# A change to a kernel

A Trainium2 kernel in Tile for eight cores. Each change is traced through the code before it is run; then its result is given, and at the end why.

## The inputs

From the reference program:

~~~python
D_MODEL = 1024
BATCH = 1
SEQ = 1024
DEPTH = 1
MEM_LEN = 256
MIX_WIDTH = D_MODEL
GDN_HEADS = 4
GDN_HEAD_DIM = 128
GDN_WIDTH = GDN_HEADS * GDN_HEAD_DIM
CFM_WIDTH = MIX_WIDTH - GDN_WIDTH
GDN_SHORT_CONV = 4
CHUNK = 64
CFM_KERNEL = 31
XATTN_HEADS = 4
XATTN_HEAD_DIM = D_MODEL // XATTN_HEADS
D_FF = 2816
FFN_CONV = 3
EPS = 1e-6
IN_COLS = 4 * GDN_WIDTH + 2 * GDN_HEADS + 2 * CFM_WIDTH
kernel_name = "hybrid_gdn_conformer_xattn_convffn"
_drawn_inputs = setup_float32
def setup_float32(seed: int = 0) -> dict:
    key = jax.random.key(0)
    ks = jax.random.split(key, 24)
    f32 = jnp.float32
    def nrm(k, shape, scale):
        return jax.random.normal(k, shape, f32) * scale
    x = nrm(ks[0], (BATCH, SEQ, D_MODEL), 1.0)
    mem = nrm(ks[1], (BATCH, MEM_LEN, D_MODEL), 1.0)
    norm_g = 1.0 + nrm(ks[2], (DEPTH, 6, D_MODEL), 0.05)
    w_in = nrm(ks[3], (DEPTH, D_MODEL, IN_COLS), D_MODEL ** -0.5)
    gdn_conv_w = nrm(ks[4], (DEPTH, GDN_SHORT_CONV, 3 * GDN_WIDTH), GDN_SHORT_CONV ** -0.5)
    gdn_a_log = jnp.log(jax.random.uniform(ks[5], (DEPTH, GDN_HEADS), f32, 1.0, 16.0))
    dt = jnp.exp(jax.random.uniform(ks[6], (DEPTH, GDN_HEADS), f32,
                                    math.log(1e-3), math.log(1e-1)))
    gdn_dt_bias = dt + jnp.log(-jnp.expm1(-dt))
    gdn_norm_g = 1.0 + nrm(ks[7], (DEPTH, GDN_HEAD_DIM), 0.05)
    cfm_dw_w = nrm(ks[8], (DEPTH, CFM_KERNEL, CFM_WIDTH), CFM_KERNEL ** -0.5)
    cfm_dw_b = nrm(ks[9], (DEPTH, CFM_WIDTH), 0.02)
    cfm_ln_g = 1.0 + nrm(ks[10], (DEPTH, CFM_WIDTH), 0.05)
    cfm_ln_b = nrm(ks[11], (DEPTH, CFM_WIDTH), 0.02)
    w_out = nrm(ks[12], (DEPTH, MIX_WIDTH, D_MODEL), MIX_WIDTH ** -0.5)
    mem_norm_g = 1.0 + nrm(ks[13], (DEPTH, D_MODEL), 0.05)
    xa_w_q = nrm(ks[14], (DEPTH, D_MODEL, D_MODEL), D_MODEL ** -0.5)
    xa_w_kv = nrm(ks[15], (DEPTH, D_MODEL, 2 * D_MODEL), D_MODEL ** -0.5)
    xa_w_o = nrm(ks[16], (DEPTH, D_MODEL, D_MODEL), D_MODEL ** -0.5)
    ffn_w_up = nrm(ks[17], (DEPTH, D_MODEL, 2 * D_FF), D_MODEL ** -0.5)
    ffn_conv_w = nrm(ks[18], (DEPTH, FFN_CONV, 2 * D_FF), FFN_CONV ** -0.5)
    ffn_conv_b = nrm(ks[19], (DEPTH, 2 * D_FF), 0.02)
    ffn_w_down = nrm(ks[20], (DEPTH, D_FF, D_MODEL), D_FF ** -0.5)
    return {"x": x, "mem": mem, "norm_g": norm_g, "w_in": w_in, "gdn_conv_w": gdn_conv_w,
            "gdn_a_log": gdn_a_log, "gdn_dt_bias": gdn_dt_bias, "gdn_norm_g": gdn_norm_g,
            "cfm_dw_w": cfm_dw_w, "cfm_dw_b": cfm_dw_b, "cfm_ln_g": cfm_ln_g, "cfm_ln_b": cfm_ln_b,
            "w_out": w_out, "mem_norm_g": mem_norm_g, "xa_w_q": xa_w_q, "xa_w_kv": xa_w_kv,
            "xa_w_o": xa_w_o, "ffn_w_up": ffn_w_up, "ffn_conv_w": ffn_conv_w,
            "ffn_conv_b": ffn_conv_b, "ffn_w_down": ffn_w_down}
def setup_float32(seed=0):
    import zlib
    import numpy as np
    out = dict(_drawn_inputs(seed))
    spreads = {}
    factors = {'cfm_ln_b': 4.841, 'ffn_conv_b': 4.067}
    for name, (base, spread) in spreads.items():
        noise = np.random.default_rng([zlib.crc32(name.encode()), seed]).standard_normal(out[name].shape)
        drawn = base * np.exp(spread * noise) if base else spread * noise
        out[name] = __import__('jax').numpy.asarray(drawn.astype(out[name].dtype))
    for name, factor in factors.items():
        out[name] = (out[name] * factor).astype(out[name].dtype)
    return out
def setup_inputs():
    return {k: jnp.asarray(v).astype(jnp.bfloat16) for k, v in setup_float32(0).items()}
~~~

## The kernel

This version passes the check below.

~~~python
import ml_dtypes
import numpy as np
import concourse.bass as bass
from concourse import mybir
AF = mybir.ActivationFunctionType
ALU = mybir.AluOpType
AX = mybir.AxisListType
BF = mybir.dt.bfloat16
F32 = mybir.dt.float32
G8 = [list(range(8))]
EPS = 1e-6
NEG = -30000.0
def input_shard_spec():
    return {}
def _const_bf():
    i = np.arange(128)
    blocks = [np.eye(128)]
    blocks.append(np.where(i[None, :] >= i[:, None], 0.0, NEG))
    for lv in range(7):
        s = 1 << lv
        same = (i[:, None] // (2 * s)) == (i[None, :] // (2 * s))
        lower = ((i[None, :] // s) % 2 == 1) & ((i[:, None] // s) % 2 == 0)
        m = (same & lower).astype(np.float64)
        blocks.append(-m if lv == 0 else m)
    return np.concatenate(blocks, axis=1).astype(ml_dtypes.bfloat16)
def _const_f32():
    i = np.arange(128)
    return np.concatenate([np.eye(128), (i[:, None] <= i[None, :]) * 1.0], axis=1).astype(np.float32)
def _const_core():
    t = np.zeros((8, 128, 2), np.float32)
    for c in range(8):
        t[c, :, 0] = 1.0 if c >= 4 else 0.0
        t[c, :, 1] = 1.0 if c >= 1 else 0.0
    return t
def kernel(tc, ins, outs):
    nc = tc.nc
    x = ins["x"][0]
    mem = ins["mem"][0]
    ng = ins["norm_g"][0]
    w_in = ins["w_in"][0].rearrange("(k p) c -> p k c", p=128)
    out = outs[0][0]
    pid_s = nc.sync.partition_id()
    hd_s = nc.sync.snap(pid_s % 4)
    hf_s = nc.sync.snap(pid_s // 4)
    pid_v = nc.vector.partition_id()
    hd_v = nc.vector.snap(pid_v % 4)
    hf_v = nc.vector.snap(pid_v // 4)
    prev_v = nc.vector.snap((pid_v + 7) % 8)
    V, S, P, T = nc.vector, nc.scalar, nc.gpsimd, nc.tensor
    D = nc.sync.dma_start
    DA = nc.scalar.dma_start
    import contextlib
    es = contextlib.ExitStack()
    with es:
        cst = es.enter_context(tc.sbuf_pool(name="cst", bufs=1))
        mid = es.enter_context(tc.sbuf_pool(name="mid", bufs=1))
        wp = es.enter_context(tc.sbuf_pool(name="wp", bufs=1))
        pP = es.enter_context(tc.psum_pool(name="pP", bufs=2))
        pC = es.enter_context(tc.psum_pool(name="pC", bufs=2))
        pN = es.enter_context(tc.psum_pool(name="pN", bufs=1))
        pS = es.enter_context(tc.psum_pool(name="pS", bufs=1))
        pF = es.enter_context(tc.psum_pool(name="pF", bufs=2))
        def mkps(pool, tag):
            def f(dt=F32):
                n = (512 if dt == F32 else 1024)
                return pool.tile([128, n], dt, name="ps" + tag, tag=tag)
            return f
        psP, psC, psN, psS, psF = mkps(pP, "P"), mkps(pC, "C"), mkps(pN, "N"), mkps(pS, "S"), mkps(pF, "F")
        s_send = mid.tile([128, 128], BF, name="s_send")
        s_recv = mid.tile([128, 8, 128], BF, name="s_recv")
        o_send = mid.tile([128, 8, 128], BF, name="o_send")
        o_recv = mid.tile([128, 8, 128], BF, name="o_recv")
        kv_send = mid.tile([128, 512], BF, name="kv_send")
        kv_all = mid.tile([128, 8, 512], BF, name="kv_all")
        hl_send = mid.tile([128, 16], BF, name="hl_send")
        hl_recv = mid.tile([128, 8, 16], BF, name="hl_recv")
        cctx = tc.collective(
            replica_groups=G8,
            shared_outs=[s_recv[:], o_recv[:], kv_all[:], hl_recv[:]],
            sems=4,
        )
        cc = cctx.__enter__()
        sem_s, sem_o, sem_kv, sem_hl = cc.sems
        cb = cst.tile([128, 9 * 128], BF, name="cb")
        cf = cst.tile([128, 256], F32, name="cf")
        cm = cst.tile([128, 2], F32, name="cm")
        cbd = nc.inline_tensor(_const_bf(), name="cbd")
        cfd = nc.inline_tensor(_const_f32(), name="cfd")
        cmd = nc.inline_tensor(_const_core(), name="cmd")
        ident = cb[:, 0:128]
        identf = cf[:, 0:128]
        Uf = cf[:, 128:256]
        dgc2 = wp.tile([128, 2, 31, 128], BF, name="dgc2", tag="C")
        w_q = wp.tile([128, 8, 1024], BF, name="w_q", tag="B")
        w_out = wp.tile([128, 8, 1024], BF, name="w_out", tag="A")
        epool = tc.sbuf_pool(name="early", bufs=1)
        ep = epool.__enter__()
        w_cfm = ep.tile([128, 8, 1024], BF, name="w_cfm")
        w_a = ep.tile([128, 8, 512], BF, name="w_a")
        w_ab = ep.tile([128, 8, 8], BF, name="w_ab")
        xt = [ep.tile([128, 1024], BF, name=f"xt{n}", tag="xt", bufs=4) for n in range(4)]
        xh = ep.tile([32, 1024], BF, name="xh")
        rows1 = ep.tile([124, 128], BF, name="rows1")
        rows2 = ep.tile([12, 128], BF, name="rows2")
        rowsg = ep.tile([8, 128], BF, name="rowsg")
        rows2b = ep.tile([37, 128], BF, name="rows2b")
        rows3 = ep.tile([88, 128], BF, name="rows3")
        rows4 = ep.tile([88, 128], BF, name="rows4")
        memt = [ep.tile([128, 1024], BF, name=f"memt{m}", tag="xt", bufs=4) for m in range(2)]
        w_kv = ep.tile([128, 8, 256], BF, name="w_kv")
        dt_b = ep.tile([128, 8], BF, name="dt_b")
        wa_v = w_in[:, :, 0:2048].rearrange("p k (b c) -> p k b c", b=4)
        wa_t = w_a[:].rearrange("p k (b c) -> p k b c", b=4)
        def load_wa(k0, k1, b0, b1):
            for b in range(b0, b1):
                D(out=wa_t[:, k0:k1, b, :], in_=wa_v[:, k0:k1, b, bass.ds(hd_s * 128, 128)])
        warm = cst.tile([128, 1], F32, name="warm")
        V.memset(warm[:], 0.0)
        DA(out=cb[:, 0:128], in_=cbd[:, 0:128])
        S.activation(warm[:], warm[:], AF.Tanh)
        D(out=xt[0][:], in_=x[bass.ds(hf_s * 512, 128), :])
        D(out=cm[:], in_=cmd[bass.ds(pid_s, 1)].rearrange("a p f -> (a p) f"))
        D(out=xh[:], in_=x[bass.ds(hf_s * 480, 32), :])
        DA(out=rowsg[:], in_=ng[0].rearrange("(a p) -> a p", p=128))
        DA(out=w_ab[:], in_=w_in[:, :, 2048:2056])
        for n in range(1, 4):
            D(out=xt[n][:], in_=x[bass.ds(hf_s * 512 + 128 * n, 128), :])
        load_wa(0, 8, 1, 2)
        load_wa(0, 8, 0, 1)
        src = ins["gdn_conv_w"][0].rearrange("t (b c) -> t b c", b=3)
        for t in range(3):
            D(out=rows2[4 * t:4 * t + 4, :], in_=src[:, t, bass.ds(hd_s * 128, 128)])
        load_wa(0, 8, 2, 3)
        D(out=dt_b[:, 0:4], in_=ins["gdn_a_log"][0:1, :].to_broadcast([128, 4]))
        D(out=dt_b[:, 4:8], in_=ins["gdn_dt_bias"][0:1, :].to_broadcast([128, 4]))
        D(out=cf[:], in_=cfd[:, :])
        D(out=cb[:, 128:], in_=cbd[:, 128:])
        D(out=rows1[:], in_=ins["cfm_dw_w"][0].rearrange("t (b p) -> (t b) p", p=128))
        for kk in range(4):
            D(out=w_cfm[:, 2 * kk:2 * kk + 2, :], in_=w_in[:, 2 * kk:2 * kk + 2, 2056:3080])
        load_wa(0, 8, 3, 4)
        D(out=rows2b[0:4, :], in_=ins["cfm_dw_b"][0].rearrange("(a p) -> a p", p=128))
        D(out=rows2b[4:8, :], in_=ins["cfm_ln_g"][0].rearrange("(a p) -> a p", p=128))
        D(out=rows2b[8:12, :], in_=ins["cfm_ln_b"][0].rearrange("(a p) -> a p", p=128))
        D(out=rows2b[12:20, :], in_=ng[2].rearrange("(a p) -> a p", p=128))
        D(out=rows2b[20:28, :], in_=ng[4].rearrange("(a p) -> a p", p=128))
        D(out=rows2b[28:36, :], in_=ins["mem_norm_g"][0].rearrange("(a p) -> a p", p=128))
        D(out=rows2b[36:37, :], in_=ins["gdn_norm_g"][0:1, :])
        for m in range(2):
            D(out=memt[m][:], in_=mem[m * 128:(m + 1) * 128, :])
        wkv = ins["xa_w_kv"][0].rearrange("(k p) c -> p k c", p=128)
        D(out=w_kv[:, :, 0:128], in_=wkv[:, :, bass.ds(pid_s * 128, 128)])
        D(out=w_kv[:, :, 128:256], in_=wkv[:, :, bass.ds(pid_s * 128 + 1024, 128)])
        xres = mid.tile([128, 1024], BF, name="xres")
        g1b = mid.tile([128, 1024], BF, name="g1b")
        g3b = mid.tile([128, 1024], BF, name="g3b")
        g5b = mid.tile([128, 1024], BF, name="g5b")
        fcw = ins["ffn_conv_w"][0].rearrange("t (b p) -> (t b) p", p=128)
        wo_v = ins["w_out"][0].rearrange("(k p) c -> p k c", p=128)
        wq_v = ins["xa_w_q"][0].rearrange("(k p) c -> p k c", p=128)
        wxo_v = ins["xa_w_o"][0].rearrange("(k p) c -> p k c", p=128)
        for kk in (2, 3, 0, 1):
            D(out=w_out[:, 2 * kk:2 * kk + 2, :], in_=wo_v[:, 2 * kk:2 * kk + 2, :])
        D(out=xres[:], in_=x[bass.ds(pid_s * 128, 128), :])
        D(out=g1b[:], in_=ng[1:2, :].to_broadcast([128, 1024]))
        for kk in range(4):
            D(out=w_q[:, 2 * kk:2 * kk + 2, :], in_=wq_v[:, 2 * kk:2 * kk + 2, :])
        D(out=g3b[:], in_=ng[3:4, :].to_broadcast([128, 1024]))
        D(out=g5b[:], in_=ng[5:6, :].to_broadcast([128, 1024]))
        D(out=rows3[:], in_=fcw[0:88, :])
        D(out=rows4[0:44, :], in_=fcw[88:132, :])
        D(out=rows4[44:88, :], in_=ins["ffn_conv_b"][0].rearrange("(a p) -> a p", p=128))
        ones_b = cst.tile([128, 128], BF, name="ones_b")
        P.memset(ones_b[:], 1.0)
        ones_f = cst.tile([128, 128], F32, name="ones_f")
        P.memset(ones_f[:], 1.0)
        mhalf = cst.tile([128, 8], F32, name="mhalf")
        P.memset(mhalf[:], -0.5)
        P.memset(o_send[:], 0.0)
        cnt = [0]
        last_pow = [None]
        def rstd(ss, n, inv, pool, parts=128, eps=EPS):
            cnt[0] += 1
            t = pool.tile([128, n], F32, name=f"rs{cnt[0]}")
            V.tensor_scalar(t[:parts], ss, inv, eps, ALU.mult, ALU.add)
            r = pool.tile([128, n], F32, name=f"rr{cnt[0]}")
            last_pow[0] = P.tensor_tensor(r[:parts], t[:parts], mhalf[:parts, 0:n], ALU.pow)
            return r
        def prstd(ss, pool, parts=128):
            cnt[0] += 1
            r = pool.tile([128, 1], F32, name=f"rp{cnt[0]}")
            V.tensor_scalar_add(r[:parts], ss, EPS)
            r2 = pool.tile([128, 1], F32, name=f"rq{cnt[0]}")
            P.tensor_tensor(r2[:parts], r[:parts], mhalf[:parts, 0:1], ALU.pow)
            return r2
        def to_cols(rows, nrow, name, pool, psn):
            p = psn(BF)
            n = nrow
            T.transpose(p[:, 0:nrow], rows[0:nrow, :], cb[0:nrow, 0:nrow])
            t = pool.tile([128, n], F32, name=name)
            V.tensor_copy(t[:], p[:, 0:nrow])
            return t
        g0 = cst.tile([128, 8], F32, name="g0")
        xT = ep.tile([128, 8, 544], BF, name="xT")
        junk = ep.tile([128, 1024], BF, name="junk")
        ssx = ep.tile([128, 8], F32, name="ssx")
        def diag(dst, col, n, w):
            src_ = col if n is None else col[:, :, None].to_broadcast([128, n, w])
            pat = [[-1, w]] if n is None else [[0, n], [-1, w]]
            return P.affine_select(dst, src_, pattern=pat, compare_op=ALU.is_equal, fill=0.0, base=0, channel_multiplier=1)
        def norm_T(src, parts, col, dst_lo, mask=None, dve_sq=False):
            if dve_sq:
                V.scalar_tensor_tensor(junk[:parts], src, 1.0 / 1024, src, ALU.mult, ALU.mult, accum_out=ssx[:parts, col:col + 1])
            else:
                S.activation(junk[:parts], src, AF.Square, scale=1.0 / 32, accum_out=ssx[:parts, col:col + 1])
            r = prstd(ssx[:parts, col:col + 1], ep, parts)
            if mask is not None:
                P.tensor_tensor(r[:parts], r[:parts], mask, ALU.mult)
            dr = ep.tile([128, 128], BF, name="drx", tag="drx", bufs=2)
            P.affine_select(dr[:parts, :parts], r[:parts, 0:1].to_broadcast([parts, parts]), pattern=[[-1, parts]],
                            compare_op=ALU.is_equal, fill=0.0, base=0, channel_multiplier=1)
            for hv in range(2):
                p = (psP, psC)[hv]()
                pv = p[:].rearrange("p (k t) -> p k t", k=4)
                for k in range(4):
                    T.matmul(pv[:, k, 0:parts], src[:, (4 * hv + k) * 128:(4 * hv + k + 1) * 128], dr[:parts, :parts], start=True, stop=True)
                nd = 4 if hv == 0 else 2
                V.tensor_tensor(xT[:, 4 * hv:4 * hv + nd, dst_lo:dst_lo + parts], pv[:, 0:nd, 0:parts],
                                g0[:, 4 * hv:4 * hv + nd, None].to_broadcast([128, nd, parts]), ALU.mult)
                for k in range(nd, 4):
                    S.activation(xT[:, 4 * hv + k, dst_lo:dst_lo + parts], pv[:, k, 0:parts], AF.Copy, scale=g0[:, 4 * hv + k:4 * hv + k + 1])
        p0 = psS(BF)
        T.transpose(p0[:, 0:8], rowsg[0:8, :], cb[0:8, 0:8])
        V.tensor_copy(g0[:], p0[:, 0:8])
        norm_T(xh[:], 32, 7, 0, mask=cm[0:32, 0:1], dve_sq=True)
        norm_T(xt[0][:], 128, 0, 32)
        norm_T(xt[1][:], 128, 1, 160)
        norm_T(xt[2][:], 128, 2, 288)
        norm_T(xt[3][:], 128, 3, 416)
        pr2 = to_cols(rows2, 12, "pr2", ep, psS)
        V.tensor_scalar_mul(pr2[:], pr2[:], 0.5)
        dgq = ep.tile([128, 12, 128], BF, name="dgq")
        diag(dgq[:], pr2, 12, 128)
        zT = ep.tile([128, 3, 516], BF, name="zT")
        qkvT = ep.tile([128, 3, 4, 128], BF, name="qkvT")
        p = psC()
        for b in range(3):
            for k in range(8):
                T.matmul(p[:, 4 * b:4 * b + 3], w_a[:, k, b * 128:(b + 1) * 128], xT[:, k, 29:32], start=(k == 0), stop=(k == 7))
        V.tensor_copy(zT[:, :, 0:3], p[:, 0:12].rearrange("p (b t) -> p b t", b=3)[:, :, 0:3])
        dww = to_cols(rows1, 124, "dww", ep, psN)
        dwwb = ep.tile([128, 31, 4], BF, name="dwwb")
        V.tensor_scalar_mul(dwwb[:], dww[:].rearrange("p (t b) -> p t b", b=4), 0.5)
        pab = psS()
        pabv = pab[:, 0:32].rearrange("p (n c) -> p n c", n=4)
        for n in range(4):
            for k in range(8):
                T.matmul(pabv[:, n, :], xT[:, k, 32 + 128 * n:160 + 128 * n], w_ab[:, k, :], start=(k == 0), stop=(k == 7))
        zab = ep.tile([128, 4, 8], F32, name="zab")
        V.tensor_copy(zab[:], pabv)
        zz = ep.tile([128, 2, 4], F32, name="zz")
        V.tensor_scalar(zz[:, 0], zab[:, :, bass.ds(hd_v, 1)].rearrange("p n o -> p (n o)"),
                        dt_b[:, bass.ds(hd_v + 4, 1)], None, ALU.add)
        V.tensor_copy(zz[:, 1], zab[:, :, bass.ds(hd_v + 4, 1)].rearrange("p n o -> p (n o)"))
        sc = ep.tile([128, 2, 4], F32, name="sc")
        V.scalar_tensor_tensor(sc[:], zz[:], -1.0, zz[:], ALU.mult, ALU.min)
        ee = ep.tile([128, 2, 4], F32, name="ee")
        S.activation(ee[:], sc[:], AF.Exp)
        na = ep.tile([128, 4], F32, name="na")
        S.activation(na[:], dt_b[:, 0:4], AF.Exp)
        ll = ep.tile([128, 2, 4], F32, name="ll")
        S.activation(ll[:], ee[:], AF.Ln, bias=ones_f[:, 0:1])
        gneg = ep.tile([128, 4], F32, name="gneg")
        lnb = ep.tile([128, 4], F32, name="lnb")
        V.scalar_tensor_tensor(gneg[:], zz[:, 0], 0.0, ll[:, 0], ALU.max, ALU.add)
        V.scalar_tensor_tensor(lnb[:], zz[:, 1], 0.0, ll[:, 1], ALU.min, ALU.subtract)
        V.tensor_scalar(gneg[:], gneg[:], na[:, bass.ds(hd_v, 1)], -1.0, ALU.mult, ALU.mult)
        pgc = psS()
        T.matmul(pgc[:, 0:4], Uf, gneg[:], start=True, stop=True)
        T.matmul(pgc[:, 4:8], ones_f[:], gneg[:], start=True, stop=True)
        gcl = ep.tile([128, 2, 4], F32, name="gcl")
        V.tensor_copy(gcl[:], pgc[:, 0:8].rearrange("p (a n) -> p a n", a=2))
        vx = ep.tile([128, 5, 4], F32, name="vx")
        ngc = ep.tile([128, 4], F32, name="ngc")
        V.tensor_scalar_mul(ngc[:], gcl[:, 0], -1.0)
        V.tensor_add(vx[:, 0], gcl[:, 0], lnb[:])
        V.tensor_sub(vx[:, 1], gcl[:, 1], gcl[:, 0])
        V.tensor_copy(vx[:, 2], lnb[:])
        V.tensor_copy(vx[:, 3], gcl[:, 1])
        V.tensor_scalar_add(vx[:, 4], gcl[:, 0], float(np.log(128.0 ** -0.5)))
        fx = ep.tile([128, 5, 4], F32, name="fx")
        S.activation(fx[:], vx[:], AF.Exp)
        def expmat(rowv, name):
            dg = ep.tile([128, 4, 128], F32, name="dg" + name, tag="dg", bufs=1)
            diag(dg[:], rowv, 4, 128)
            pe = psS()
            pev = pe[:].rearrange("p (n t) -> p n t", n=4)
            T.matmul(pe[:], ident, cb[:, None, 128:256].to_broadcast([128, 4, 128]), start=True, stop=False)
            T.matmul(pe[:], ones_f[:], dg[:].rearrange("p n t -> p (n t)"), start=False, stop=True)
            e = ep.tile([128, 4, 128], BF, name="e" + name)
            for n in range(4):
                S.activation(e[:, n, :], pev[:, n, :], AF.Exp, bias=ngc[:, n:n + 1])
            return e
        e1 = expmat(vx[:, 0], "1")
        def evac(i, dst, srcv):
            (S.copy if i % 2 == 0 else V.tensor_copy)(dst, srcv)
        def proj(n):
            c0 = 32 + 128 * n
            p = psP()
            pv = p[:, 0:384].rearrange("p (b t) -> p b t", b=3)
            for b in (1, 0, 2):
                for k in range(8):
                    T.matmul(pv[:, b, :], w_a[:, k, b * 128:(b + 1) * 128], xT[:, k, c0:c0 + 128], start=(k == 0), stop=(k == 7))
            evac(0, zT[:, :, 3 + 128 * n:131 + 128 * n], pv)
        def conv(n):
            p2 = psC()
            pv2 = p2[:, 0:384].rearrange("p (b t) -> p b t", b=3)
            for b in range(3):
                for t in range(4):
                    T.matmul(pv2[:, b, :], dgq[:, 4 * b + t, :], zT[:, b, 128 * n + t:128 * n + t + 128], start=(t == 0), stop=(t == 3))
            th = ep.tile([128, 3, 128], BF, name="thq", tag="thq", bufs=2)
            S.activation(th[:], pv2, AF.Tanh)
            qk = qkvT[:, 0:2, n, :]
            V.scalar_tensor_tensor(qkvT[:, :, n, :], th[:], 1.0, pv2, ALU.add, ALU.mult)
            sq = ep.tile([128, 2, 128], BF, name="sq", tag="sq", bufs=2)
            V.tensor_mul(sq[:], qk, qk)
            pn = (psN, psS)[n % 2]()
            for b in range(2):
                T.matmul(pn[:, b:b + 1], sq[:, b, :], ones_b[:, 0:1], start=True, stop=True)
            r = rstd(pn[:, 0:2], 2, 1.0, ep)
            dr = ep.tile([128, 2, 128], BF, name="dr", tag="dr", bufs=2)
            last_pow[0] = diag(dr[:], r, 2, 128)
            T.matmul(pn[:, 0:256], ones_b[:], dr[:].rearrange("p b t -> p (b t)"), start=True, stop=True)
            V.tensor_tensor(qk, qk, pn[:, 0:256].rearrange("p (b t) -> p b t", b=2), ALU.mult)
        drm = []
        for m in range(2):
            S.activation(junk[:], memt[m][:], AF.Square, scale=1.0 / 32, accum_out=ssx[:, 4 + m:5 + m])
            r = prstd(ssx[:, 4 + m:5 + m], ep)
            dr = ep.tile([128, 128], BF, name=f"drm{m}")
            diag(dr[:], r[:, 0:1].to_broadcast([128, 128]), None, 128)
            drm.append(dr)
        for n in range(4):
            proj(n)
            conv(n)
        l2_pow = last_pow[0]
        e2 = expmat(vx[:, 4], "2")
        qT, kT, vT = qkvT[:, 0], qkvT[:, 1], qkvT[:, 2]
        KV = ep.tile([128, 4, 256], BF, name="KV")
        kd = ep.tile([128, 4, 128], BF, name="kd")
        qf = ep.tile([128, 4, 128], BF, name="qf")
        AT = ep.tile([128, 4, 128], BF, name="AT")
        wu = ep.tile([128, 4, 256], BF, name="wu")
        def msk(lv):
            return cb[:, None, 256 + lv * 128:384 + lv * 128].to_broadcast([128, 2, 128])
        idb2 = cb[:, None, 0:128].to_broadcast([128, 2, 128])
        BT = [[None] * 7, [None] * 7]
        Nm, Mm = [None, None], [None, None]
        def v2(p):
            return p[:, 0:256].rearrange("p (n t) -> p n t", n=2)
        def l_part(hh):
            sl = slice(2 * hh, 2 * hh + 2)
            pk = (psP, psC)[hh]()
            for n in range(2):
                T.matmul(pk[:, n * 128:(n + 1) * 128], kT[:, 2 * hh + n, :], kT[:, 2 * hh + n, :], start=True, stop=True)
            LT = ep.tile([128, 2, 128], BF, name=f"LT{hh}")
            V.tensor_tensor(LT[:], v2(pk), e1[:, sl, :], ALU.mult)
            nm = ep.tile([128, 2, 128], BF, name="Nm", tag=f"Nm{hh}", bufs=2)
            V.tensor_tensor(nm[:], LT[:], msk(0), ALU.mult)
            V.tensor_tensor(nm[:], nm[:], idb2, ALU.add)
            for lv in range(1, 7):
                BT[hh][lv] = ep.tile([128, 2, 128], BF, name=f"BT{hh}{lv}", tag=f"BT{hh}", bufs=5)
                V.tensor_tensor(BT[hh][lv][:], LT[:], msk(lv), ALU.mult)
            pm = (psP, psC)[hh](BF)
            mm = ep.tile([128, 2, 128], BF, name="Mm", tag=f"Mm{hh}", bufs=2)
            for n in range(2):
                T.transpose(pm[:, n * 128:(n + 1) * 128], nm[:, n, :], ident)
            S.copy(mm[:], pm[:, 0:256].rearrange("p (n t) -> p n t", n=2))
            Nm[hh], Mm[hh] = nm, mm
        dgc = []
        for b in range(4):
            dgb = ep.tile([128, 31, 128], BF, name=f"dgc{b}") if b < 2 else dgc2[:, b - 2]
            with tc.issue_after(l2_pow.ins):
                for t0, t1 in ((0, 8), (8, 16), (16, 24), (24, 31)):
                    P.affine_select(dgb[:, t0:t1, :], dwwb[:, t0:t1, b:b + 1].to_broadcast([128, t1 - t0, 128]),
                                    pattern=[[0, t1 - t0], [-1, 128]], compare_op=ALU.is_equal, fill=0.0, base=0, channel_multiplier=1)
            dgc.append(dgb)
        l_part(0)
        l_part(1)
        pr = to_cols(rows2b, 37, "pr", cst, psS)
        dwb, lng, lnbi = pr[:, 0:4], pr[:, 4:8], pr[:, 8:12]
        g2, g4, gm, gng = pr[:, 12:20], pr[:, 20:28], pr[:, 28:36], pr[:, 36:37]
        V.tensor_scalar_mul(pr[:, 4:12], pr[:, 4:12], 0.5)
        V.tensor_scalar_mul(pr[:, 36:37], pr[:, 36:37], 0.5)
        for lv in range(1, 7):
            last = lv == 6
            X = [None, None]
            for hh in range(2):
                px = (psP, psC)[hh]()
                for n in range(2):
                    T.matmul(px[:, n * 128:(n + 1) * 128], BT[hh][lv][:, n, :], Mm[hh][:, n, :], start=True, stop=True)
                X[hh] = ep.tile([128, 2, 128], BF, name="X", tag=f"X{hh}", bufs=2)
                S.mul(X[hh][:], v2(px), -1.0)
            for hh in range(2):
                pn = (psP, psC)[hh]()
                if not last:
                    for n in range(2):
                        T.matmul(pn[:, 256 + n * 128:384 + n * 128], Nm[hh][:, n, :], X[hh][:, n, :], start=True, stop=False)
                        T.matmul(pn[:, 256 + n * 128:384 + n * 128], ident, Mm[hh][:, n, :], start=False, stop=True)
                for n in range(2):
                    T.matmul(pn[:, n * 128:(n + 1) * 128], X[hh][:, n, :], Nm[hh][:, n, :], start=True, stop=True)
                N2 = ep.tile([128, 2, 128], BF, name="Nm", tag=f"Nm{hh}", bufs=2)
                if not last:
                    M2 = ep.tile([128, 2, 128], BF, name="Mm", tag=f"Mm{hh}", bufs=2)
                    mv = pn[:, 256:512].rearrange("p (n t) -> p n t", n=2)
                    evac(hh, M2[:], mv)
                    Mm[hh] = M2
                V.tensor_tensor(N2[:], Nm[hh][:], v2(pn), ALU.add)
                Nm[hh] = N2
        def fb(i):
            return fx[:, i, :, None].to_broadcast([128, 4, 128])
        def tok(src):
            p = psN(BF)
            for n in range(4):
                T.transpose(p[:, n * 128:(n + 1) * 128], src[:, n, :], ident)
            return p[:, 0:512].rearrange("p (n t) -> p n t", n=4)
        pkt = tok(kT)
        V.tensor_tensor(KV[:, :, 0:128], pkt, fb(0), ALU.mult)
        V.tensor_tensor(kd[:], pkt, fb(1), ALU.mult)
        V.tensor_tensor(KV[:, :, 128:256], tok(vT), fb(2), ALU.mult)
        V.tensor_tensor(qf[:], tok(qT), fb(4), ALU.mult)
        for hh in range(2):
            pq = psN()
            for n in range(2):
                T.matmul(pq[:, n * 128:(n + 1) * 128], kT[:, 2 * hh + n, :], qT[:, 2 * hh + n, :], start=True, stop=True)
            V.tensor_tensor(AT[:, 2 * hh:2 * hh + 2, :], v2(pq), e2[:, 2 * hh:2 * hh + 2, :], ALU.mult)
        PT = ep.tile([128, 4, 128], BF, name="PT")
        for hh in range(2):
            pw = (psP, psC)[hh]()
            pwv = pw[:].rearrange("p (n t) -> p n t", n=2)
            for n in range(2):
                T.matmul(pwv[:, n, :], Nm[hh][:, n, :], KV[:, 2 * hh + n, :], start=True, stop=True)
            S.mul(wu[:, 2 * hh:2 * hh + 2, 0:128], pwv[:, :, 0:128], -1.0)
            V.tensor_copy(wu[:, 2 * hh:2 * hh + 2, 128:256], pwv[:, :, 128:256])
            pp = psN()
            ppv = v2(pp)
            for n in range(2 * hh, 2 * hh + 2):
                T.matmul(ppv[:, n - 2 * hh, :], wu[:, n, 0:128], kd[:, n, :], start=True, stop=True)
                V.scalar_tensor_tensor(PT[:, n, :], ident, fx[:, 3, n:n + 1], ppv[:, n - 2 * hh, :], ALU.mult, ALU.add)
        SG = [None] * 5
        for n in range(4):
            pc = psS()
            T.matmul(pc[:, 0:128], kd[:, n, :], wu[:, n, 128:256], start=True, stop=(n == 0))
            if n > 0:
                T.matmul(pc[:, 0:128], PT[:, n, :], SG[n][:, 0:128], start=False, stop=True)
            if n < 3:
                SG[n + 1] = ep.tile([128, 256], BF, name=f"SG{n + 1}")
                V.tensor_copy(SG[n + 1][:, 0:128], pc[:, 0:128])
                T.matmul(pc[:, 128:256], PT[:, n, :], SG[n][:, 128:256] if n > 0 else ident, start=True, stop=True)
                S.copy(SG[n + 1][:, 128:256], pc[:, 128:256])
            else:
                V.tensor_copy(s_send[:], pc[:, 0:128])
        inc = cc.remote_dma_broadcast_einops(s_recv[:], s_send[:], remote_sem=sem_s, repeat="R p f -> S p R f")
        cc.wait_inc(sem_s, inc, acquire=[s_recv[:]], expected_ns=2000)
        pqt = psP()
        pqtv = pqt[:].rearrange("p (n t) -> p n t", n=4)
        for n in range(4):
            T.matmul(pqtv[:, n, :], qf[:, n, :], ident, start=True, stop=False)
            T.matmul(pqtv[:, n, :], wu[:, n, 0:128], AT[:, n, :], start=False, stop=True)
        QT = ep.tile([128, 4, 128], BF, name="QT")
        S.copy(QT[:], pqtv)
        pqg = psP()
        pqgv = pqg[:].rearrange("p (n t) -> p n t", n=4)
        for n in range(1, 4):
            T.matmul(pqgv[:, n, :], SG[n][:, 128:256], QT[:, n, :], start=True, stop=True)
        QG = ep.tile([128, 4, 128], BF, name="QG")
        S.copy(QG[:, 1:4, :], pqgv[:, 1:4, :])
        zg = ep.tile([128, 4, 128], BF, name="zg")
        for n in range(4):
            pgt = psF()
            for k in range(8):
                T.matmul(pgt[:, 0:128], xT[:, k, 32 + 128 * n:160 + 128 * n], w_a[:, k, 384:512], start=(k == 0), stop=(k == 7))
            tg = ep.tile([128, 128], BF, name="tg", tag="tg", bufs=4)
            S.activation(tg[:], pgt[:, 0:128], AF.Tanh, scale=0.5)
            zr = ep.tile([128, 128], BF, name="zr", tag="zr", bufs=4)
            S.copy(zr[:], pgt[:, 0:128])
            V.scalar_tensor_tensor(zg[:, n, :], tg[:], 1.0, zr[:], ALU.add, ALU.mult)
        s_in = ep.tile([128, 128], BF, name="s_in")
        s_in_i = V.tensor_scalar_mul(s_in[:], s_recv[:, bass.ds(hd_v, 1), :].rearrange("p o f -> p (o f)"), cm[:, 0:1])
        po = psP()
        pov = po[:].rearrange("p (n t) -> p n t", n=4)
        for n in range(4):
            T.matmul(pov[:, n, :], AT[:, n, :], wu[:, n, 128:256], start=True, stop=False)
            if n > 0:
                T.matmul(pov[:, n, :], QT[:, n, :], SG[n][:, 0:128], start=False, stop=False)
            po_i = T.matmul(pov[:, n, :], (QT if n == 0 else QG)[:, n, :], s_in[:], start=False, stop=True)
        sso = ep.tile([128, 4], F32, name="sso")
        og = ep.tile([128, 4, 128], BF, name="og")
        jko = ep.tile([128, 128], BF, name="jko")
        for n in range(4):
            S.activation(jko[:], pov[:, n, :], AF.Square, accum_out=sso[:, n:n + 1])
        V.tensor_tensor(og[:], pov, zg[:], ALU.mult)
        ro = rstd(sso[:], 4, 1.0 / 128, ep)
        V.tensor_tensor(o_send[:, bass.ds(hf_v * 4, 4), :], og[:], ro[:, :, None].to_broadcast([128, 4, 128]), ALU.mult)
        inc = cc.remote_dma_broadcast_einops(o_recv[:], o_send[:], remote_sem=sem_o, rearrange="R p S f -> S p R f")
        cc.wait_inc(sem_o, inc, acquire=[o_recv[:]], expected_ns=2000)
        xl = ep.tile([128, 8, 160], BF, name="xl", tag="dgq")
        V.tensor_copy(xl[:], xT[:, :, bass.ds(hd_v * 128, 160)])
        cg = ep.tile([128, 4, 160], BF, name="cg")
        for b in range(4):
            pa = psF()
            for half in (1, 0):
                col = half * 512 + b * 128
                for k in range(8):
                    T.matmul(pa[:, half * 160:half * 160 + 160], w_cfm[:, k, col:col + 128], xl[:, k, :], start=(k == 0), stop=(k == 7))
            th = ep.tile([128, 160], BF, name="th", tag="th", bufs=2)
            S.activation(th[:], pa[:, 160:320], AF.Tanh, scale=0.5)
            ca = ep.tile([128, 160], BF, name="ca", tag="ca", bufs=2)
            S.copy(ca[:], pa[:, 0:160])
            V.scalar_tensor_tensor(cg[:, b, :], th[:], 1.0, ca[:], ALU.add, ALU.mult)
        cv = ep.tile([128, 4, 128], BF, name="cv", tag="e1")
        for b in range(4):
            pcv = psF()
            with tc.issue_after(po_i.ins) if b >= 2 else contextlib.nullcontext():
                for t in range(31):
                    T.matmul(pcv[:, 0:128], dgc[b][:, t, :], cg[:, b, 2 + t:130 + t], start=(t == 0), stop=(t == 30))
            S.activation(cv[:, b, :], pcv[:, 0:128], AF.Identity, bias=dwb[:, b:b + 1])
        with tc.issue_after(s_in_i.ins):
            pmu = psF()
            for b in range(4):
                T.matmul(pmu[:, 0:128], ones_b[:], cv[:, b, :], start=(b == 0), stop=(b == 3))
            xc = ep.tile([128, 4, 128], F32, name="xc", tag="dg", bufs=1)
            V.scalar_tensor_tensor(xc[:], pmu[:, None, 0:128].to_broadcast([128, 4, 128]), -1.0 / 512, cv[:], ALU.mult, ALU.add)
            xs = ep.tile([128, 4, 128], BF, name="xs", tag="e2")
            S.activation(xs[:], xc[:], AF.Square)
            pvr = psF()
            for b in range(4):
                T.matmul(pvr[:, 128:129], xs[:, b, :], ones_b[:, 0:1], start=(b == 0), stop=(b == 3))
            rl = rstd(pvr[:, 128:129], 1, 1.0 / 512, ep)
            dl = ep.tile([128, 128], F32, name="dl")
            V.tensor_scalar_mul(dl[:], identf, rl[:, 0:1])
            T.matmul(pvr[:, 0:128], ones_f[:], dl[:], start=True, stop=True)
            V.tensor_tensor(xc[:], xc[:], pvr[:, None, 0:128].to_broadcast([128, 4, 128]), ALU.mult)
            cT = mid.tile([128, 4, 128], BF, name="cT")
            vc = ep.tile([128, 4, 128], BF, name="vc")
            tcf = ep.tile([128, 4, 128], BF, name="tcf")
            for b in range(4):
                V.tensor_scalar(vc[:, b, :], xc[:, b, :], lng[:, b:b + 1], lnbi[:, b:b + 1], ALU.mult, ALU.add)
            for b in range(4):
                S.activation(tcf[:, b, :], xc[:, b, :], AF.Tanh, scale=lng[:, b:b + 1], bias=lnbi[:, b:b + 1])
            V.scalar_tensor_tensor(cT[:], tcf[:], 1.0, vc[:], ALU.add, ALU.mult)
        ssr = cst.tile([128, 1], F32, name="ssr")
        S.activation(junk[:], xres[:], AF.Square, scale=1.0 / 32, accum_out=ssr[:, 0:1])
        V.tensor_scalar_add(ssr[:], ssr[:], EPS)
        mT = ep.tile([128, 8, 256], BF, name="mT", tag="zT")
        for m in range(2):
            dr = drm[m]
            for hv in range(2):
                p = psF()
                pv = p[:].rearrange("p (k t) -> p k t", k=4)
                for k in range(4):
                    T.matmul(pv[:, k, :], memt[m][:, (4 * hv + k) * 128:(4 * hv + k + 1) * 128], dr[:], start=True, stop=True)
                if hv == 0:
                    V.tensor_tensor(mT[:, 0:4, m * 128:(m + 1) * 128], pv, gm[:, 0:4, None].to_broadcast([128, 4, 128]), ALU.mult)
                else:
                    for k in range(4):
                        S.activation(mT[:, 4 + k, m * 128:(m + 1) * 128], pv[:, k, :], AF.Copy, scale=gm[:, 4 + k:5 + k])
        pkk = psF()
        for k in range(8):
            T.matmul(pkk[:, 0:256], w_kv[:, k, 0:128], mT[:, k, :], start=(k == 0), stop=(k == 7))
        for m in range(2):
            for k in range(8):
                T.matmul(pkk[:, 256 + m * 128:384 + m * 128], mT[:, k, m * 128:(m + 1) * 128], w_kv[:, k, 128:256], start=(k == 0), stop=(k == 7))
        S.copy(kv_send[:], pkk[:])
        inc = cc.remote_dma_broadcast_einops(kv_all[:], kv_send[:], remote_sem=sem_kv, repeat="R p f -> S p R f")
        cc.wait_inc(sem_kv, inc, acquire=[kv_all[:]])
        f3 = to_cols(rows3, 88, "f3", cst, psS)
        f4 = to_cols(rows4, 88, "f4", cst, psS)
        por = psN(BF)
        porv = por[:, 0:512].rearrange("p (n t) -> p n t", n=4)
        orv = ep.tile([128, 4, 128], BF, name="orv")
        V.tensor_copy(orv[:], o_recv[:, bass.ds(hf_v * 4, 4), :])
        for n in range(4):
            T.transpose(porv[:, n, :], orv[:, n, :], ident)
        oT = mid.tile([128, 4, 128], BF, name="oT")
        V.tensor_scalar_mul(oT[:], porv, gng[:, 0:1])
        y = [psC(), psC()]
        for j in range(2):
            for b in range(4):
                T.matmul(y[j][:], oT[:, b, :], w_out[:, b, j * 512:(j + 1) * 512], start=(b == 0), stop=False)
        for j in range(2):
            for b in range(4):
                T.matmul(y[j][:], cT[:, b, :], w_out[:, 4 + b, j * 512:(j + 1) * 512], start=False, stop=(b == 3))
        w_o = wp.tile([128, 8, 1024], BF, name="w_o", tag="C")
        for kk in range(4):
            D(out=w_o[:, 2 * kk:2 * kk + 2, :], in_=wxo_v[:, 2 * kk:2 * kk + 2, :])
        epool.__exit__(None, None, None)
        lpool = es.enter_context(tc.sbuf_pool(name="late", bufs=1, reuse_waits="tile"))
        wup_v = ins["ffn_w_up"][0].rearrange("(k p) c -> p k c", p=128)
        wdn_v = ins["ffn_w_down"][0].rearrange("(k p) c -> p k c", p=128)
        w_up_t = [lpool.tile([128, 8, 2, 256], BF, name=f"wu{i}") for i in range(8)]
        w_down_t = [lpool.tile([128, 2, 1024], BF, name=f"wd{i}") for i in range(9)]
        mp = es.enter_context(tc.sbuf_pool(name="mp", bufs=1))
        def load_ffn(i):
            for j in range(2):
                D(out=w_up_t[i][:, :, j, :], in_=wup_v[:, :, j * 2816 + i * 256:j * 2816 + (i + 1) * 256])
            D(out=w_down_t[i][:] if i < 9 else w_down_t[i], in_=wdn_v[:, 2 * i:2 * i + 2, :])
        def gate(i, src_):
            for sl in (w_up_t[i][:, 0, 0, 0:1], w_up_t[i][:, 0, 1, 0:1], w_down_t[i][:, 0, 0:1]):
                P.tensor_copy(sl, src_)
        for i in range(4):
            gate(i, oT[:, 0, 0:1])
            load_ffn(i)
        jk2 = mid.tile([128, 512], BF, name="jk2")
        jk3 = mid.tile([128, 512], BF, name="jk3")
        def gain_part(yb, gb, hin=None):
            cnt[0] += 1
            c0 = mp.tile([128, 2], F32, name=f"c0{cnt[0]}")
            cs = mp.tile([128, 2, 2], F32, name=f"cs{cnt[0]}")
            yg = []
            for j in range(2):
                sl = slice(j * 512, (j + 1) * 512)
                t = mp.tile([128, 512], F32, name="pt", tag="pt", bufs=2)
                S.activation(jk2[:], yb[j][:], AF.Square, scale=1.0 / 32, accum_out=c0[:, j:j + 1])
                V.tensor_tensor(t[:], yb[j][:], gb[:, sl], ALU.mult)
                if hin is not None:
                    S.activation(jk2[:], t[:], AF.Square, scale=1.0 / 32, accum_out=cs[:, j, 0:1])
                    V.scalar_tensor_tensor(jk3[:], t[:], 2.0 / 1024, hin[:, sl], ALU.mult, ALU.mult, accum_out=cs[:, j, 1:2])
                yg.append(t)
            t = mp.tile([128, 1], F32, name=f"ct{cnt[0]}")
            V.tensor_scalar(t[:], c0[:, 0:1], c0[:, 1:2], EPS, ALU.add, ALU.add)
            r = mp.tile([128, 1], F32, name=f"cr{cnt[0]}")
            P.tensor_tensor(r[:], t[:], mhalf[:, 0:1], ALU.pow)
            return yg, r, cs
        def resid(yb, gb, hin, ssin, gcol, hout, dstT):
            yg, r, cs = gain_part(yb, gb, hin)
            n_ = cnt[0]
            cc2 = mp.tile([128, 2], F32, name=f"cq{n_}")
            V.tensor_add(cc2[:], cs[:, 0], cs[:, 1])
            v_ = mp.tile([128, 1], F32, name=f"cv{n_}")
            V.scalar_tensor_tensor(v_[:], cc2[:, 0:1], r[:, 0:1], cc2[:, 1:2], ALU.mult, ALU.add)
            so = mp.tile([128, 1], F32, name=f"so{n_}")
            V.scalar_tensor_tensor(so[:], v_[:], r[:, 0:1], ssin, ALU.mult, ALU.add)
            r2 = mp.tile([128, 1], F32, name=f"c2{n_}")
            P.tensor_tensor(r2[:], so[:], mhalf[:, 0:1], ALU.pow)
            d2 = mp.tile([128, 128], BF, name=f"d2{n_}")
            diag(d2[:], r2[:, 0:1].to_broadcast([128, 128]), None, 128)
            for j in range(2):
                sl = slice(j * 512, (j + 1) * 512)
                V.scalar_tensor_tensor(hout[:, sl], yg[j][:], r[:, 0:1], hin[:, sl], ALU.mult, ALU.add)
            for j in range(2):
                p = psF()
                pv = p[:].rearrange("p (k t) -> p k t", k=4)
                for k in range(4):
                    T.matmul(pv[:, k, :], hout[:, j * 512 + k * 128:j * 512 + (k + 1) * 128], d2[:], start=True, stop=True)
                ka = 0 if j == 0 else 2
                V.tensor_tensor(dstT[:, 4 * j + ka:4 * j + 4, :], pv[:, ka:4, :], gcol[:, 4 * j + ka:4 * j + 4, None].to_broadcast([128, 4 - ka, 128]), ALU.mult)
                for k in range(ka):
                    S.activation(dstT[:, 4 * j + k, :], pv[:, k, :], AF.Copy, scale=gcol[:, 4 * j + k:4 * j + k + 1])
            return so
        hT = mp.tile([128, 8, 128], BF, name="hT")
        h1 = mp.tile([128, 1024], BF, name="h1", tag="h1", bufs=1)
        h2 = mp.tile([128, 1024], BF, name="h2")
        so1 = resid(y, g1b, xres, ssr[:, 0:1], g2, h1, hT[:])
        for i in range(4, 7):
            gate(i, hT[:, 0, 0:1])
            load_ffn(i)
        qhT = mp.tile([128, 8, 128], BF, name="qhT")
        oaT = mp.tile([128, 8, 128], BF, name="oaT")
        mx = mp.tile([128, 4], F32, name="mx")
        sm = mp.tile([128, 4], F32, name="sm")
        pnn = []
        for g in range(2):
            p = psP()
            pv = p[:].rearrange("p (c t) -> p c t", c=4)
            for c in range(4):
                for k in range(8):
                    T.matmul(pv[:, c, :], w_q[:, k, (4 * g + c) * 128:(4 * g + c + 1) * 128], hT[:, k, :], start=(k == 0), stop=(k == 7))
            S.copy(qhT[:, 4 * g:4 * g + 2, :], pv[:, 0:2, :])
            V.tensor_copy(qhT[:, 4 * g + 2:4 * g + 4, :], pv[:, 2:4, :])
            psc = psF()
            scv = psc[:].rearrange("p (h m) -> p h m", h=2)
            for h2_ in range(2):
                for c in range(2):
                    T.matmul(scv[:, h2_, :], qhT[:, 4 * g + 2 * h2_ + c, :], kv_all[:, 4 * g + 2 * h2_ + c, 0:256], start=(c == 0), stop=(c == 1))
            gs = slice(2 * g, 2 * g + 2)
            V.reduce_max(mx[:, gs], scv, AX.X)
            V.tensor_scalar_mul(mx[:, gs], mx[:, gs], -1.0 / 16)
            pe_ = mp.tile([128, 2, 256], BF, name=f"pe{g}")
            for h2_ in range(2):
                hh = 2 * g + h2_
                S.activation(pe_[:, h2_, :], scv[:, h2_, :], AF.Exp, bias=mx[:, hh:hh + 1], scale=1.0 / 16, accum_out=sm[:, hh:hh + 1])
            V.reciprocal(sm[:, gs], sm[:, gs])
            pnn.append(pe_)
        for g in range(2):
            pt = (psN, psS)[g](BF)
            pn_ = mp.tile([128, 2, 256], BF, name=f"pn{g}")
            for h2_ in range(2):
                V.tensor_scalar_mul(pn_[:, h2_, :], pnn[g][:, h2_, :], sm[:, 2 * g + h2_:2 * g + h2_ + 1])
                for m in range(2):
                    T.transpose(pt[:, (2 * h2_ + m) * 128:(2 * h2_ + m + 1) * 128], pn_[:, h2_, m * 128:(m + 1) * 128], ident)
            pT = mp.tile([128, 4, 128], BF, name=f"pT{g}")
            evac(g + 1, pT[:], pt[:, 0:512].rearrange("p (m t) -> p m t", m=4))
            pov2 = psP()
            for h2_ in range(2):
                for c in range(2):
                    for m in range(2):
                        T.matmul(pov2[:, (2 * h2_ + c) * 128:(2 * h2_ + c + 1) * 128],
                                 kv_all[:, 4 * g + 2 * h2_ + c, 256 + m * 128:384 + m * 128], pT[:, 2 * h2_ + m, :], start=(m == 0), stop=(m == 1))
            pov2v = pov2[:].rearrange("p (c t) -> p c t", c=4)
            S.copy(oaT[:, 4 * g:4 * g + 2, :], pov2v[:, 0:2, :])
            V.tensor_copy(oaT[:, 4 * g + 2:4 * g + 4, :], pov2v[:, 2:4, :])
        wA = wp.tile([128, 8, 2, 512], BF, name="wA", tag="A")
        wB = wp.tile([128, 8192], BF, name="wB", tag="B")
        w_up_t += [wA[:, :, :, 0:256], wA[:, :, :, 256:512],
                   wB[:, 0:4096].rearrange("p (k j c) -> p k j c", k=8, j=2)]
        w_down_t += [wB[:, 4096:6144].rearrange("p (a c) -> p a c", a=2),
                     wB[:, 6144:8192].rearrange("p (a c) -> p a c", a=2)]
        y = [psC(), psC()]
        for j in range(2):
            for k in range(8):
                T.matmul(y[j][:], oaT[:, k, :], w_o[:, k, j * 512:(j + 1) * 512], start=(k == 0), stop=(k == 7))
        fT = mp.tile([128, 8, 130], BF, name="fT")
        resid(y, g3b, h1, so1[:, 0:1], g4, h2, fT[:, :, 2:130])
        V.tensor_copy(hl_send[:].rearrange("p (k t) -> p k t", t=2), fT[:, :, 128:130])
        inc = cc.remote_dma_broadcast_einops(hl_recv[:], hl_send[:], remote_sem=sem_hl, repeat="R p f -> S p R f")
        cc.wait_inc(sem_hl, inc, acquire=[hl_recv[:]], expected_ns=2000)
        V.tensor_scalar_mul(fT[:, :, 0:2], hl_recv[:, bass.ds(prev_v, 1), :].rearrange("p o (k t) -> p (o k) t", t=2), cm[:, 1:2])
        for i in range(7, 11):
            gate(i, fT[:, 0, 0:1])
            load_ffn(i)
        yf = [psC(), psC()]
        def fcol(t, blk):
            idx = t * 44 + blk
            return f3[:, idx:idx + 1] if idx < 88 else f4[:, idx - 88:idx - 87]
        for i in range(22):
            wt = w_up_t[i // 2]
            cs = (i % 2) * 128
            p = (psP, psF, psS, psP, psF)[i % 5]()
            pv = p[:, 0:260].rearrange("p (j t) -> p j t", j=2)
            for j in range(2):
                for k in range(8):
                    T.matmul(pv[:, j, :], wt[:, k, j, cs:cs + 128], fT[:, k, :], start=(k == 0), stop=(k == 7))
            u = []
            for j in range(2):
                blk = i + 22 * j
                t0 = mp.tile([128, 128], F32, name=f"t0{j}", tag=f"t0{j}", bufs=2)
                S.activation(t0[:], pv[:, j, 2:130], AF.Identity, scale=fcol(2, blk), bias=f4[:, 44 + blk:45 + blk])
                V.scalar_tensor_tensor(t0[:], pv[:, j, 1:129], fcol(1, blk), t0[:], ALU.mult, ALU.add)
                V.scalar_tensor_tensor(t0[:], pv[:, j, 0:128], fcol(0, blk), t0[:], ALU.mult, ALU.add)
                u.append(t0)
            sa = mp.tile([128, 128], F32, name="sa", tag="sa", bufs=2)
            S.activation(sa[:], u[0][:], AF.Silu)
            gt = mp.tile([128, 128], BF, name="gt", tag="gt", bufs=3)
            P.tensor_tensor(gt[:], sa[:], u[1][:], ALU.mult)
            for j in range(2):
                T.matmul(yf[j][:], gt[:], w_down_t[i // 2][:, i % 2, j * 512:(j + 1) * 512], start=(i == 0), stop=(i == 21))
        ob = mp.tile([128, 1024], BF, name="ob", tag="h1", bufs=1)
        yg, r5, _ = gain_part(yf, g5b)
        for j in range(2):
            sl = slice(j * 512, (j + 1) * 512)
            V.scalar_tensor_tensor(ob[:, sl], yg[j][:], r5[:, 0:1], h2[:, sl], ALU.mult, ALU.add)
        cctx.__exit__(None, None, None)
        fin = wp.tile([128, 8, 1024], BF, name="fin", tag="C")
        with tc.collective(replica_groups=G8, shared_outs=[fin[:]], sems=1) as c2:
            inc = c2.remote_dma_broadcast_einops(fin[:], ob[:], remote_sem=c2.sems[0], repeat="R p f -> S p R f")
            c2.wait_inc(c2.sems[0], inc, acquire=[fin[:]])
        D(out=out.rearrange("(r p) c -> p r c", p=128), in_=fin[:])
~~~

## The check

Each version is built for the chip and then run in the instruction-level simulator with its race detector on. The run must end, and the outputs must be finite and agree with the reference within bounds. A version can fail by a data race, a semaphore race, a deadlock, NaN or inf, wrong values, a read of memory that it has not written, or a refusal by the build. The simulator fills memory that was never written with NaN and refuses most reads of bytes that still belong to an earlier tile. Tile gives a tile its slot at its first write; tiles of one tag take their slots in the order in which the code first writes them, while other ready work may be reordered; a deadlock over slots is found when the kernel is built.

## Change 1, to the kernel above

~~~diff
--- before.py
+++ after.py
@@ -2,6 +2,7 @@
 import numpy as np
 import concourse.bass as bass
 from concourse import mybir
+from concourse.libnrt import PhysicalAddress, get_dma_mask_from_physical, logical_to_physical_core_id
 AF = mybir.ActivationFunctionType
 ALU = mybir.AluOpType
 AX = mybir.AxisListType
@@ -728,6 +729,10 @@
         for i in range(7, 11):
             gate(i, fT[:, 0, 0:1])
             load_ffn(i)
+        cctx.__exit__(None, None, None)
+        fin = wp.tile([128, 8, 1024], BF, name="fin", tag="C")
+        c2ctx = tc.collective(replica_groups=G8, shared_outs=[fin[:]], sems=2)
+        c2 = c2ctx.__enter__()
         yf = [psC(), psC()]
         def fcol(t, blk):
             idx = t * 44 + blk
@@ -743,14 +748,14 @@
             u = []
             for j in range(2):
                 blk = i + 22 * j
-                t0 = mp.tile([128, 128], F32, name=f"t0{j}", tag=f"t0{j}", bufs=2)
+                t0 = mp.tile([128, 128], F32, name=f"t0{j}", tag=f"t0{j}", bufs=4)
                 S.activation(t0[:], pv[:, j, 2:130], AF.Identity, scale=fcol(2, blk), bias=f4[:, 44 + blk:45 + blk])
                 V.scalar_tensor_tensor(t0[:], pv[:, j, 1:129], fcol(1, blk), t0[:], ALU.mult, ALU.add)
                 V.scalar_tensor_tensor(t0[:], pv[:, j, 0:128], fcol(0, blk), t0[:], ALU.mult, ALU.add)
                 u.append(t0)
-            sa = mp.tile([128, 128], F32, name="sa", tag="sa", bufs=2)
+            sa = mp.tile([128, 128], F32, name="sa", tag="sa", bufs=3)
             S.activation(sa[:], u[0][:], AF.Silu)
-            gt = mp.tile([128, 128], BF, name="gt", tag="gt", bufs=3)
+            gt = mp.tile([128, 128], BF, name="gt", tag="gt", bufs=4)
             P.tensor_tensor(gt[:], sa[:], u[1][:], ALU.mult)
             for j in range(2):
                 T.matmul(yf[j][:], gt[:], w_down_t[i // 2][:, i % 2, j * 512:(j + 1) * 512], start=(i == 0), stop=(i == 21))
@@ -759,9 +764,23 @@
         for j in range(2):
             sl = slice(j * 512, (j + 1) * 512)
             V.scalar_tensor_tensor(ob[:, sl], yg[j][:], r5[:, 0:1], h2[:, sl], ALU.mult, ALU.add)
-        cctx.__exit__(None, None, None)
-        fin = wp.tile([128, 8, 1024], BF, name="fin", tag="C")
-        with tc.collective(replica_groups=G8, shared_outs=[fin[:]], sems=1) as c2:
-            inc = c2.remote_dma_broadcast_einops(fin[:], ob[:], remote_sem=c2.sems[0], repeat="R p f -> S p R f")
-            c2.wait_inc(c2.sems[0], inc, acquire=[fin[:]])
-        D(out=out.rearrange("(r p) c -> p r c", p=128), in_=fin[:])
+        for arm in tc.SwitchCoreId([mybir.EngineType.Pool]):
+            r = arm.logical % 8
+            me = logical_to_physical_core_id(arm.logical, arm.node_id_4, trn_type="TRN2")
+            root = logical_to_physical_core_id(arm.logical - r, arm.node_id_4, trn_type="TRN2")
+            pa = PhysicalAddress.from_phys(root, node_id=arm.node_id_4)
+            for j in range(2):
+                sl = slice(j * 512, (j + 1) * 512)
+                c2.remote_dma(fin[:, r, sl], ob[:, sl], remote_sem=c2.sems[j], pid=pa.pnc, routing_id=pa.rid,
+                              dma_engine_mask=get_dma_mask_from_physical(me, root))
+            for j in range(2):
+                if r == 0:
+                    tot = 0
+                    for q in range(8):
+                        pq = logical_to_physical_core_id(arm.logical + q, arm.node_id_4, trn_type="TRN2")
+                        tot += bin(get_dma_mask_from_physical(pq, root)).count("1")
+                    c2.wait_inc(c2.sems[j], tot, acquire=[fin[:, :, j * 512:(j + 1) * 512]])
+        for j in range(2):
+            sl = slice(j * 512, (j + 1) * 512)
+            D(out=out.rearrange("(r p) c -> p r c", p=128)[:, :, sl], in_=fin[:, :, sl])
+        c2ctx.__exit__(None, None, None)
~~~

### Trace

1. The hunks, in order.
- Import: three names from `concourse.libnrt`. No memory is touched.
- Before the FFN loop: `cctx.__exit__` moves up; `fin` (tag "C" of `wp`, 16384 bytes a partition) and a collective with `sems=2` are created there instead of at the end.
- Loop tags in `mp`: `t00` and `t01` go from 2 to 4 slots, `sa` from 2 to 3, `gt` from 3 to 4.
- Tail: the broadcast of `ob` into every core's `fin` is replaced by two half-row `remote_dma` calls per core, aimed at `root`. Waits exist only where `r == 0`. The store of `fin` becomes two half stores, outside the switch. `c2ctx` closes last.

2. Early exit of `cctx`. Does any transfer into its shared outputs remain open? The last is `cc.wait_inc(sem_hl, inc, acquire=[hl_recv[:]], expected_ns=2000)`. The read of `hl_recv` that builds `fT[:, :, 0:2]` stands before the exit. `s_recv`, `o_recv` and `kv_all` were waited on earlier, and no later line sends with `cc`. The four waits close this.

3. Slot of `fin`. Tag "C" has one slot and three tiles in turn: `dgc2` (2*31*128*2 = 15872 bytes), `w_o` (16384), `fin` (16384). The last readers of `w_o` are the matmuls `T.matmul(y[j][:], oaT[:, k, :], w_o[...])`, written before the new `fin`. No later line uses `w_o`, so no slot cycle shows. Opening the context before the loop gives the same order of first writes in tag "C".

4. The loop tags by hand. Trip 0 writes slot 0 of `t00`, `t01`, `sa`, `gt`. With 4 slots, trip 4 is the first reuse of `t00`; `sa` reuses at trip 3, `gt` at trip 4. Trip 10 takes `t00` slot 2, `sa` slot 1, `gt` slot 2. Trip 21 takes `t00` slot 1, `sa` slot 0, `gt` slot 1. Every reader belongs to the same trip, so ordering holds. Cost in bytes a partition: `t0` tags 2*2*512 = 2048, `sa` 512, `gt` 128*2 = 256. Growth is 2816 bytes.

5. Is there room? The late phase holds `cst`, `mid`, `wp`, `late` and `mp` together; `early` has closed. Sizes are padded to 32 bytes a partition.
- `wp`: A, B and C at 16384 each = 49152.
- `late`: 8 `wu` tiles of 8*2*256*2 = 8192 give 65536; 9 `wd` tiles of 4096 give 36864. Sum 102400.
- `mid`: `s_send` 256; `s_recv`, `o_send`, `o_recv` 6144; `kv_send` 1024; `kv_all` 8192; `hl_send` 32; `hl_recv` 256; `xres`, `g1b`, `g3b`, `g5b` 8192; `cT`, `oT`, `jk2`, `jk3` 4096. Sum 28192.
- `cst`: `cb` 2304, `cf` 1024, `cm` 32, `warm` 32, `ones_b` 256, `ones_f` 512, `mhalf` 32, `g0` 32, `ssr` 32, `pr` 160, `f3` 352, `f4` 352. Sum 5120.

6. `mp` before the change.
- `gain_part`, three calls of four 32-byte tiles: 384. `pt`: 2*2048 = 4096.
- `resid`, two calls of four small tiles plus `d2` (256): 768.
- `hT`, `h1` (shared with `ob`), `h2`, `qhT`, `oaT`: 10240. `mx`, `sm`: 64.
- `pe`, `pn`, `pT`, two of each at 1024: 6144. `fT`: 8*130*2 = 2080.
- `t0` tags 2048, `sa` 1024, `gt` 768: 3840.
The sum is 27616.

7. Totals. Before: 49152 + 102400 + 28192 + 5120 + 27616 = 212480. The Trainium skill, page "SBUF — State Buffer", gives 224 KiB active less 16 KiB of descriptor scratch, about 208 KiB, or 212992 bytes. The earlier version leaves 512 bytes. After: 212480 + 2816 = 215296, which is 2304 bytes over. Does the early phase matter more? No: its pool closes before `late` opens, and no early tile grows.

8. Can something shrink to pay for it? `fin` takes the existing C slot, and `ob` still takes `h1`. No `mp`, `mid` or `cst` tile is removed by the diff. The temporaries named with `cnt[0]` have separate names and so separate slots. Even counting small tiles unpadded recovers only several hundred bytes (about 26 of 32 in some thirty tiles), less than 2304. The growth therefore does not fit in the stated usable size. The one uncertainty is whether the builder keeps exactly that 16 KiB back.

9. Tail on the root, should the build go on. Core 0 has r = 0, so it writes `fin[:, 0, sl]`; core 3 writes `fin[:, 3, sl]` on `root`; core 7 writes `fin[:, 7, sl]`. The eight destinations are disjoint, and each half has its own semaphore, `c2.sems[j]`. The wait value `tot` sums the bits of the eight masks. Whether one mask bit yields one increment is decided in `remote_dma`, whose lines are not printed. `acquire=[fin[:, :, j * 512:(j + 1) * 512]]` orders the root's store behind the wait.

10. Tail on core 3. Who writes its local `fin`? All eight `remote_dma` calls name `root` through `pa.pnc` and `pa.rid`, so none lands on core 3. `if r == 0:` also leaves it without a wait. Yet `D(out=..., in_=fin[:, :, sl])` stands outside the switch and runs on every core. Core 3's slot C last held `w_o`, so the store reads bytes that no one wrote as `fin`. That is a read of another tile's data on seven cores, and their `out` would hold weights. If only core 0's output were compared, the refusal of stale reads would still apply unless the shared-output declaration marks the bytes.

11. Remaining operands. `ob[:, sl]` and `fin[:, r, sl]` are both [128, 512] bf16 in SBUF, so shapes agree. `tc.SwitchCoreId([mybir.EngineType.Pool])` lists Pool, the engine that issues the sends; `ob` is written by VectorE, an edge left to Tile. PSUM tags and banks are unchanged.

12. Weighing. The space overrun of step 7 would be met first, at the build, and does not depend on a schedule; the unwritten `fin` of step 10 would be met only in the run. The forecast is a refusal by the build for lack of SBUF space, with the stale read on non-root cores as the second likeliest failure.

Verdict before the run: the build refuses it (chance of passing: 14 in 100).

### Result

The version was refused by the build.

~~~text
ValueError: Not enough space for pool "mp" with 29.71875 kb per partition, max_allocated=0 in MemoryType.SB. There was 27.3125 kb per partition left
Pool allocated at kernel.py:682
~~~

## Why change 1 failed

Another version passed the same check. Against the failing version:

~~~diff
--- before.py
+++ after.py
@@ -152,7 +152,7 @@
         wkv = ins["xa_w_kv"][0].rearrange("(k p) c -> p k c", p=128)
         D(out=w_kv[:, :, 0:128], in_=wkv[:, :, bass.ds(pid_s * 128, 128)])
         D(out=w_kv[:, :, 128:256], in_=wkv[:, :, bass.ds(pid_s * 128 + 1024, 128)])
-        xres = mid.tile([128, 1024], BF, name="xres")
+        xres = mid.tile([128, 1024], BF, name="xres", tag="xres")
         g1b = mid.tile([128, 1024], BF, name="g1b")
         g3b = mid.tile([128, 1024], BF, name="g3b")
         g5b = mid.tile([128, 1024], BF, name="g5b")
@@ -660,7 +660,7 @@
             return so
         hT = mp.tile([128, 8, 128], BF, name="hT")
         h1 = mp.tile([128, 1024], BF, name="h1", tag="h1", bufs=1)
-        h2 = mp.tile([128, 1024], BF, name="h2")
+        h2 = mid.tile([128, 1024], BF, name="h2", tag="xres")
         so1 = resid(y, g1b, xres, ssr[:, 0:1], g2, h1, hT[:])
         for i in range(4, 7):
             gate(i, hT[:, 0, 0:1])
@@ -731,6 +731,8 @@
             load_ffn(i)
         cctx.__exit__(None, None, None)
         fin = wp.tile([128, 8, 1024], BF, name="fin", tag="C")
+        for q in range(8):
+            V.memset(fin[:, q, :], 0.0)
         c2ctx = tc.collective(replica_groups=G8, shared_outs=[fin[:]], sems=2)
         c2 = c2ctx.__enter__()
         yf = [psC(), psC()]
@@ -748,12 +750,12 @@
             u = []
             for j in range(2):
                 blk = i + 22 * j
-                t0 = mp.tile([128, 128], F32, name=f"t0{j}", tag=f"t0{j}", bufs=4)
+                t0 = mp.tile([128, 128], F32, name=f"t0{j}", tag=f"t0{j}", bufs=3)
                 S.activation(t0[:], pv[:, j, 2:130], AF.Identity, scale=fcol(2, blk), bias=f4[:, 44 + blk:45 + blk])
                 V.scalar_tensor_tensor(t0[:], pv[:, j, 1:129], fcol(1, blk), t0[:], ALU.mult, ALU.add)
                 V.scalar_tensor_tensor(t0[:], pv[:, j, 0:128], fcol(0, blk), t0[:], ALU.mult, ALU.add)
                 u.append(t0)
-            sa = mp.tile([128, 128], F32, name="sa", tag="sa", bufs=3)
+            sa = mp.tile([128, 128], F32, name="sa", tag="sa", bufs=2)
             S.activation(sa[:], u[0][:], AF.Silu)
             gt = mp.tile([128, 128], BF, name="gt", tag="gt", bufs=4)
             P.tensor_tensor(gt[:], sa[:], u[1][:], ALU.mult)
~~~

The build refuses because pool "mp" does not fit. The loop edits `bufs=2` to `bufs=4` on `t00` and `t01` (2 tags, 2 more slots, 512 bytes: 2048), `bufs=2` to `bufs=3` on `sa` (512) and `bufs=3` to `bufs=4` on `gt` (256) add 2816 bytes a partition. The pool's tiles, padded to 32 bytes, sum to 27616 before and 30432 after, which is the message's 29.71875 kb. The message leaves 27.3125 kb, or 27968 bytes, so 2464 are missing. The passing kernel fitted with 352 to spare.

The rule is the message's: a pool must fit in what the open pools leave.

The repair cures it. `h2` moves to `mid` under `tag="xres"`, sharing a slot whose last read is in the first `resid` call (2048 saved); `t0` at `bufs=3` saves 1024 and `sa` at `bufs=2` saves 512, giving 26848. Both parts are needed: `h2` alone leaves 28384, the slot counts alone 28896. The added `V.memset(fin[:, q, :], 0.0)` answers another fault, the stale `fin` on the other seven cores.

On a chip. The build refuses this version, so no program exists and nothing reaches a chip.

The trace in hindsight. Steps 6 and 7 decided it; step 6's 27616 plus 2816 is exactly the message's 30432.

Step 7 is false in "The earlier version leaves 512 bytes" (352) and in "2304 bytes over" (2464). Its pools outside `mp` recount to 184864, so, against the stated 208 KiB, 160 more bytes are held or kept back where the printed lines do not show. Step 8's doubt about the 16 KiB scratch is settled only to that extent.

Step 10 is false in "All eight `remote_dma` calls": two per core make sixteen.

Step 10's stale `fin` was not run in the failing version; the passing version lacks it, through the memset. Step 9's mask count rested on unprinted lines; the passing version keeps it, which settles it for the simulator.

To carry over. When an edit raises `bufs` on several tags of a pool opened late, add up that pool in padded bytes and compare it with what the other open pools leave, because a few hundred bytes of slack vanish at one more slot.
